# A change to a kernel

A Trainium2 kernel in raw Bass. Each change is traced through the code before it is run; then its result is given, and at the end why.

## The inputs

From the reference program:

~~~python
D_MODEL = 1024
BATCH = 1
SEQ = 512
DEPTH = 2
GRID_W = 64
CTX_LEN = 256
N_MIXERS = 2
RET_HEADS = 4
RET_QK_DIM = D_MODEL // RET_HEADS
RET_V_DIM = 2 * D_MODEL // RET_HEADS
RET_CHUNK = 128
DECAY_EXP_FWD = 5.0
DECAY_EXP_BWD = 5.5
ROPE_BASE = 10000.0
CONV_WIDTH = 3
FFN_HIDDEN = -(-8 * D_MODEL // (3 * 256)) * 256
N_RET_LAYERS = (DEPTH + N_MIXERS - 1) // N_MIXERS
N_CONV_LAYERS = DEPTH // N_MIXERS
EPS = 1e-6
DEPTH_2 = 1
CHUNK = 64
Q_BLOCK = 128
NORM_EPS = 1e-6
GDN_HEADS = 4
GDN_HEAD_DIM = 128
GDN_WIDTH = GDN_HEADS * GDN_HEAD_DIM
CONV_WIDTH_2 = 4
MLA_HEADS = 8
MLA_NOPE_DIM = 64
MLA_ROPE_DIM = 32
MLA_V_DIM = 64
MLA_Q_RANK = 256
MLA_KV_RANK = 128
MLA_WIDTH = MLA_HEADS * MLA_V_DIM
ROPE_THETA = 10000.0
MIX_WIDTH = GDN_WIDTH + MLA_WIDTH
D_FF = 4 * D_MODEL
IN_SIZES = (GDN_WIDTH, GDN_WIDTH, GDN_WIDTH, GDN_WIDTH, GDN_HEADS, GDN_HEADS,
            MLA_Q_RANK, MLA_KV_RANK, MLA_ROPE_DIM)
_drawn_inputs = setup_inputs
def setup_inputs(seed=0):
    out = dict(first_inputs(seed))
    for name, value in second_inputs(seed + 1).items():
        if name != "x":
            out[name + "_2"] = value
    return out
def setup_inputs(seed=0):
    import zlib
    import numpy as np
    out = dict(_drawn_inputs(seed))
    spreads = {}
    factors = {'norm_mix': 2.668, 'norm_ffn': 4.438, 'q_norm_2': 3.432}
    for name, (base, spread) in spreads.items():
        noise = np.random.default_rng([zlib.crc32(name.encode()), seed]).standard_normal(out[name].shape)
        drawn = base * np.exp(spread * noise) if base else spread * noise
        out[name] = __import__('jax').numpy.asarray(drawn.astype(out[name].dtype))
    for name, factor in factors.items():
        out[name] = (out[name] * factor).astype(out[name].dtype)
    return out
~~~

## The kernel

This version passes the check below. Parts that the changes do not touch are left out, as marked.

~~~python
from contextlib import ExitStack
import numpy as np
import concourse.bass as bass
from concourse import mybir
P = 128
D = 1024
KT = D // P
T = 512
TT = T // P
C = 256
CT = C // P
EPS = 1e-6
SLAB = 2048
RH = 4
RD = D // RH
RV = 2 * D // RH
RDT, RVT = RD // P, RV // P
# ... lines 18 to 20 left out
GRID_W = 64
FT = 22
FCH = (12, 10)
# ... lines 24 to 39 left out
RET = 0
FFN0 = RET + 8 * RH
CONV = FFN0 + FT + FT // 2
FFN1 = CONV + 16
# ... lines 44 to 46 left out
STAGES = ("ret", "ffn0", "conv", "ffn1", "mix", "all")
UPTO = "all"
ENDS = {"ret": FFN0 + 2, "ffn0": CONV, "conv": FFN1 + 2, "ffn1": MIX, "mix": FFN2 + 2, "all": N_SLABS}
# ... lines 50 to 57 left out
N_VEC = _at
F32 = mybir.dt.float32
F32R = mybir.dt.float32r
I32 = mybir.dt.int32
# ... lines 62 to 68 stand in the diff
        return STAGES.index(stage) <= done_at
    with ExitStack() as ctx:
        def sem(name):
            return ctx.enter_context(nc.semaphore(name))
        def sb(name, shape, dt=F32, scope=ctx):
            return scope.enter_context(nc.sbuf_tensor(name, shape, dt))
        PS = ctx.enter_context(nc.psum_tensor("PS", [P, 8, 512], F32))
        raw = sb("raw", [P, 2, SLAB])
        w_hi = sb("w_hi", [P, 2, SLAB], F32R)
        w_lo = sb("w_lo", [P, 2, SLAB], F32R)
        x = sb("x", [P, KT, T])
        vec = sb("vec", [P, N_VEC])
        silu_c = sb("silu_c", [P, KT, 2])
        mod = sb("mod", [P, 2 * 6 * KT])
        mod_ctx = sb("mod_ctx", [P, 2 * KT])
        gain = sb("gain", [P, 5, KT])
        ones = sb("ones", [P, P])
# ... lines 86 to 89 left out
        acc = sb("acc", [P, D])
        sq = acc[:, :].rearrange("p (two t) -> p two t", two=2)
        with ExitStack() as own:
            with ExitStack() as start:
                early_raw = sb("early_raw", [P, 4, SLAB], F32, start)
            act_hi = sb("act_hi", [P, KT, T], F32R, own)
# ... lines 96 to 111 stand in the diff
                rope = sb("rope", [P, 2 * (T // GRID_W + GRID_W)], F32, ret)
                pre = [rv[:, 2 * a:2 * a + 2, :].rearrange("p a b -> p (a b)") for a in range(3)]
                pre.append(rg[:, 0:2, :].rearrange("p a b -> p (a b)"))
                std_c, rstd_c = rs[:, 4, 0:C], rs[:, 5, 0:C]
                xc = rs[:, 0:4, :].rearrange("p a b -> p (a b)").rearrange("p (k t) -> p k t", k=KT)
            with ExitStack() as ffn:
                hid_hi = sb("hid_hi", [P, FCH[0], T], F32R, ffn)
                hid_lo = sb("hid_lo", [P, FCH[0], T], F32R, ffn)
# ... lines 120 to 122 left out
            early.close()
            with ExitStack() as mix:
                qkv = sb("qkv", [P, NCONV, T], F32, mix)
                gate = sb("gate", [P, GH, T], F32, mix)
# ... lines 127 to 200 left out
        pv_ready = sem("pv_ready")
        osq_ready = sem("osq_ready")
        osum_ready = sem("osum_ready")
        ostd_ready = sem("ostd_ready")
# ... lines 205 to 212 stand in the diff
        hid_hi_done = sem("hid_hi_done")
        hid_lo_done = sem("hid_lo_done")
        pads_zero = sem("pads_zero")
        conv_step = sem("conv_step")
# ... lines 217 to 224 left out
        unit_step = sem("unit_step")
# ... lines 226 to 338 left out
        GCOL, BETA, RK, EG, KBS, GL, KD, KDS, EGL, TMP = range(10)
        col = lambda i, c, h: cols[:, i, c, h:h + 1]
# ... lines 341 to 349 left out
        def _(sp):
            def load(n, j):
                sp.dma_start(raw[:, j, :], slabs[bass.ds(n, 1)].rearrange("o p n -> p (o n)")).then_inc(slab_landed[j], 16)
# ... lines 353 to 367 left out
        def _(pool):
            def load(n, j):
                pool.dma_start(ada_raw[:, j, :], ada[bass.ds(n, 1)].rearrange("o p n -> p (o n)")).then_inc(ada_landed[j], 16)
            for a in range(6):
                pool.dma_start(early_slab[a], ada[a]).then_inc(early_landed[a], 16)
# ... lines 373 to 378 left out
        def _(pe):
# ... lines 380 to 400 left out
            def gathered_sum(q, b=7):
                for k, part in ((5, std[:, :]), (6, sq[:, 0, :]), (7, sq[:, 1, :])):
                    pe.wait_ge(sq_ready, 8 * q + k + 1)
                    pe.wait_ge(sq_used, 8 * q + k)
                    pe.matmul(PS[:, b, :], ones[:, :], part, start=(k == 5), stop=(k == 7)).then_inc(sq_used, 1)
# ... lines 406 to 414 left out
            for j in range(2):
                for m in range(KT):
                    at = 2 * m + j
# ... lines 418 to 428 left out
            for j in range(2):
                for m in range(KT):
                    at = 2 * m + j
# ... lines 432 to 434 left out
            with pe.Fori(0, RH) as h:
# ... lines 436 to 480 left out
                for j in range(2):
# ... lines 482 to 487 left out
                    for e in range(0 if j else RVT):
                        pe.wait_ge(osq_ready, h * 4 + (e + 1))
                        mm = pe.matmul(bank(7), ones[:, :], rs[:, e, :], start=(e == 0), stop=(e == RVT - 1))
# ... lines 491 to 500 stand in the diff
                    for m in (1, 2, 3, 4, 6, 0, 7, 5):
                        if kk == 0 and m == 1:
# ... lines 503 to 510 stand in the diff
                pe.wait_ge(w_lo_done, n0 + 8)
                pe.wait_ge(ry_lo_done, h * 4 + 4)
                for s, m in enumerate(FIN):
                    for kk in range(2):
# ... lines 515 to 521 stand in the diff
                        if j == 0:
                            pe.wait_ge(act_silu, i * 2 + (seen + 2))
                            mm = tile_pair(n, 0, act, lo_ready, parts)
                        for m in range(2 if j else 0):
# ... lines 526 to 538 stand in the diff
                    pe.wait_ge(w_lo_done, i * 2 + (n + j + 1))
                    for kk in range(2):
# ... lines 541 to 548 stand in the diff
                pe.wait_ge(lo_done, seen)
                slab(0, 0, True)
                slab(0, 1)
                full, rest = divmod(tiles // 2, 2)
                last = full if rest else full - 1
                with pe.Fori(1, last) as i:
                    for j in range(2):
                        slab(i, j)
                if not rest:
                    slab(last, 0)
                j = 1 - rest
                pe.wait_ge(lo_done, seen + 2)
                pe.wait_ge(w_lo_done, n + tiles // 2)
                for s, b in enumerate(FIN):
                    for kk in range(2):
                        mm = product(bank(b), wcols(n + j, kk * D + b * P, kk * D + (b + 1) * P),
                                     part(tiles - 2 + kk), False, kk == 1)
# ... lines 566 to 582 stand in the diff
                with pe.Fori(0, 2) as i:
                    for j in range(2):
                        pe.wait_ge(w_lo_done, i * 2 + (n + j + 1))
                        for m in range(2):
# ... lines 587 to 589 left out
            def finish_two_turns(n, moving, ready, before, free, norm):
# ... lines 591 to 593 left out
                    tile_pair(n + j, 2 * (j % 2), moving, ready, before).then_inc(slab_done, 1)
                if norm:
                    gathered_sum(nth(norm))
            parts_of = lambda name: 8 * nth_split(name)
# ... lines 598 to 611 stand in the diff
                with pe.Fori(0, 3) as i:
                    for j in range(2):
                        pe.wait_ge(w_lo_done, i * 2 + (n + j + 1))
                        if j == 0:
                            pe.wait_ge(cvin_done, i * 4 + 2)
                            mm = tile_pair(n, 0, act, lo_ready, parts_of("pre2"))
# ... lines 618 to 647 left out
                for t in range(2 * GH):
                    pe.wait_ge(qsq_ready, t + 1)
                    for c in range(TT):
                        at = c * 2 * GH + t
# ... lines 652 to 730 left out
                pe.sem_inc(slab_done, 2)
# ... lines 732 to 820 left out
                for c in range(TT):
# ... lines 822 to 843 left out
                    pe.matmul(bank(3), ones[:, :], sq[:, c % 2, :], start=True, stop=True).then_inc(gss_ready, 1)
# ... lines 845 to 855 left out
            if has("all"):
                norm_sum(nth("ffn2"))
                n = FFN2
                seen = 0
                for c, tiles in enumerate(F2CH):
                    if c:
                        pe.wait_ge(f2_copied, 5)
                    with pe.Fori(0, tiles // 4) as i:
                        for j in range(2):
                            pe.wait_ge(w_lo_done, i * 2 + (n + j + 1))
                            if j == 0:
                                pe.wait_ge(relu_done, i * 4 + (seen + 2))
                                mm = tile_pair(n, 0, act, lo_ready, parts_of("ffn2"))
                            for m in range(2 if j else 0):
                                pe.wait_ge(relu_done, i * 4 + (seen + 2 * j + m + 1))
# ... lines 871 to 873 left out
                    seen += tiles
                    if c:
                        pe.wait_ge(f2_copied, KT)
                    down(n, tiles, hid2_hi, hid2_lo, h2_lo_done, seen, relu_done, seen + 4, "last" if c else None)
                    n += tiles // 2
        @block.scalar
        def _(act):
# ... lines 881 to 886 stand in the diff
            def after(n, i=0, step=2):
                act.wait_ge(slab_done, i * step + (n + 1))
                round_slab(n + 2, i, step)
            def square(q, k, src, width=T):
# ... lines 891 to 894 left out
                first = norms[q] in gathered and k == 0
                act.activation(std[:, :] if first else sq[:, k % 2, 0:width], src, ACT.Square).then_inc(sq_ready, 1)
            def squares(q, src, width=T, order=range(KT), made=None, before=0):
                for k, b in enumerate(order):
                    if made is not None:
# ... lines 900 to 909 left out
            act.sem_inc(act_silu, 2)
            act.sem_inc(hid_hi_done, 2)
            act.wait_ge(vec_landed, 16)
            for j, name in enumerate(("c", "c_ctx")):
                act.activation(silu_c[:, :, j], vec[:, VEC[name]:VEC[name] + KT], ACT.Silu).then_inc(silu_c_done, 1)
# ... lines 915 to 917 left out
            root(0, T, D)
            act.wait_ge(xc_landed, 16)
            squares(1, lambda k: xc[:, k, :], C)
            root(1, C, D, 6, std_c)
            act.dma_start(rope[:, :], rope1).then_inc(rope_landed, 16)
# ... lines 923 to 928 stand in the diff
            with act.Fori(0, RH) as h:
                after(0, h, 8)
                after(1, h, 8)
                act.activation(rk[:, :, T:T + C], PS[:, 4, :].rearrange("p (m t) -> p m t", m=RDT),
# ... lines 933 to 938 left out
                act.dma_start(toep[:, :], decay[bass.ds(h + 1, 1)].rearrange("o p n -> p (o n)")).then_inc(toep_landed, 16)
                act.wait_ge(pv_ready, h * 4 + 4)
                for e in range(RVT):
                    act.activation(rs[:, e, :], bank(BANK_O[e]), ACT.Square).then_inc(osq_ready, 1)
                for j in range(2):
                    after(4 + j, h, 8)
                    for m in range(2):
                        act.activation(rg[:, 2 * j + m, :], bank(BANK_G[2 * j + m]), ACT.Silu).then_inc(g_done, 1)
# ... lines 947 to 954 left out
            act.wait_ge(toep_landed, 16 * (RH + 1))
# ... lines 956 to 959 left out
            def up(n, tiles, seen, func=ACT.Silu):
                with act.Fori(0, tiles // 2) as i:
                    after(n, i)
                    for m in range(2):
                        act.wait_ge(hraw_ready, i * 2 + (seen + m + 1))
                        act.activation(sg[:, m, :], bank(m), func).then_inc(act_silu, 1)
                    after(n + 1, i)
                    for m in range(0 if func == ACT.Copy else 2):
                        act.wait_ge(hraw_ready, i * 2 + (seen + m + 3))
                        act.activation(hid_hi[:, bass.ds(i * 2 + m, 1), :].rearrange("p o t -> p (o t)"),
                                       hraw[:, m, :], ACT.Copy).then_inc(hid_hi_done, 1)
            def down(n, tiles):
                full, rest = divmod(tiles // 2, 2)
                with act.Fori(0, full - 1) as i:
                    after(n, i)
                    after(n + 1, i)
                for j in range(1 + rest):
                    after_static(n + 2 * full - 2 + j)
            def swiglu(n, seen):
                for c, tiles in enumerate(FCH):
                    up(n, tiles, seen)
                    n += tiles
                    seen += tiles
                    down(n, tiles)
                    n += tiles // 2
                    if c == 0:
                        after_static(n - 1)
            def norm(name, shift, last_slab, order=range(KT), made=None, before=0):
# ... lines 988 to 1030 left out
            if has("mix"):
                squares(nth("final"), x_tile, T, FIN, down_added, 24)
                root(nth("final"), T, D)
                act.wait_ge(slab_done, MIX)
                act.dma_start(con[:, :], consts).then_inc(con_landed, 16)
                act.dma_start(heads_c[:, :], per_head).then_inc(heads_landed, 16)
                act.dma_start(pos_i, positions).then_inc(pos_landed, 16)
# ... lines 1038 to 1042 left out
                with act.Fori(0, 3) as i:
# ... lines 1044 to 1049 left out
                    for c in range(4):
                        act.wait_ge(conv2_done, i * 4 + (c + 5))
                        act.activation(qkv[:, bass.ds(i * 4 + c, 1), :].rearrange("p o t -> p (o t)"), cv[:, c, :],
                                       ACT.Silu).then_inc(silu2_done, 1)
                for j in range(2):
                    after_static(n + 6 + j)
                    for m in range(2):
                        act.activation(gate[:, 2 * j + m, :], bank(2 * j + m), ACT.Silu).then_inc(gate2_done, 1)
# ... lines 1058 to 1105 left out
                def exps(h, t):
# ... lines 1107 to 1110 left out
                    act.activation(pr[t][:, 0:(t + 1) * P], PS[:, 2 + t, 0:(t + 1) * P], ACT.Exp, bias=small[:, 1, t:t + 1],
                                   scale=QK ** -0.5, accum_out=small[:, 2, t:t + 1]).then_inc(exp_done, 1)
# ... lines 1113 to 1132 left out
                for c in range(TT):
# ... lines 1134 to 1143 left out
                    for h in range(GH):
                        act.activation(kbg[:, c, hs(h)], PS[:, 5, hs(h)], ACT.Copy, scale=col(KBS, c, h)).then_inc(kvt_done, 1)
                        act.activation(k_at(h, c), PS[:, 5, hs(h)], ACT.Copy, scale=col(KDS, c, h)).then_inc(kvt_done, 1)
                        act.activation(v_at(h, c), PS[:, 6, hs(h)], ACT.Copy, scale=col(BETA, c, h)).then_inc(kvt_done, 1)
# ... lines 1148 to 1187 left out
            if has("all"):
                norm2("ffn2", x_tile, lambda k: act_hi[:, k, :], range(KT), post_done)
                n, seen = FFN2, 0
                for c, tiles in enumerate(F2CH):
                    with act.Fori(0, tiles // 4) as i:
                        for j in range(2):
                            after(n + j, i)
                            for m in range(2):
                                t = 2 * j + m
                                act.wait_ge(sqr_done, i * 4 + (seen + t + 1))
                                act.activation(sg2[:, m, :], bank(t), ACT.Relu).then_inc(relu_done, 1)
                            for m in range(2):
                                t = 2 * j + m
                                act.wait_ge(sqr_done, i * 4 + (seen + t + 3))
# ... lines 1202 to 1215 left out
        def _(dve):
            links = [0]
            def link(ins):
                links[0] += 1
                ins.then_inc(vchain, 1)
                dve.wait_ge(vchain, links[0])
            dve.memset(ones[:, :], 1.0).then_inc(consts_set, 1)
# ... lines 1223 to 1227 left out
            def norm_tail(name, src, g, shift, hi, lo, width, inverse=None):
# ... lines 1229 to 1233 left out
                def rest(k):
                    dve.wait_ge(hi_ready, 8 * q + k + 1)
                    dve.scalar_tensor_tensor(out=lo(k), in0=normed[:, k % 2, 0:width], scalar=shift(k),
                                             in1=hi(k).bitcast(F32), op0=ALU.add, op1=ALU.subtract).then_inc(lo_ready, 1)
# ... lines 1238 to 1245 left out
            def gather(name, k):
# ... lines 1247 to 1249 left out
                dve.tensor_tensor(std[:, :], std[:, :], sq[:, k % 2, :], ALU.add).then_inc(sq_used, 1)
            def make_gain(i, norm_col, scale):
                dve.scalar_tensor_tensor(out=gain[:, i, :], in0=scale, scalar=1.0, in1=vec[:, norm_col:norm_col + KT],
                                         op0=ALU.add, op1=ALU.mult).then_inc(gain_done, 1)
            def unit(i, parts=range(4)):
# ... lines 1255 to 1278 stand in the diff
            dve.wait_ge(silu_c_done, 2)
            for a in range(7):
                if a < 6:
                    dve.wait_ge(early_landed[a], 16)
                else:
                    dve.wait_ge(ada_landed[0], 32)
                for kk in range(2):
                    k = 2 * (a % 4) + kk
                    w = early_slab[a][:, kk * D:(kk + 1) * D]
                    for j in range(2):
                        to = pre[2 * (a // 4) + j]
                        step = (2 * a + kk) * 2 + j
                        if k == 0:
                            ins = dve.tensor_scalar(to, w, silu_c[:, 0, j:j + 1], None, ALU.mult)
                        else:
                            dve.wait_ge(pre_step, step - 1)
                            ins = dve.scalar_tensor_tensor(out=to, in0=w, scalar=silu_c[:, k, j:j + 1], in1=to,
                                                           op0=ALU.mult, op1=ALU.add)
                        ins.then_inc(pre_step, 1)
                dve.wait_ge(pre_step, 4 * (a + 1))
                if a in (0, 1, 6):
                    dve.sem_inc(ada_used, 1)
                if a in (3, 6):
                    dve.sem_inc(pre_ready, 1)
# ... lines 1303 to 1309 left out
            dve.tensor_tensor(both(mod), sums[:, :, :, 0], both(vec), ALU.add).then_inc(mod0_summed, 1)
            dve.tensor_tensor(both(mod_ctx), sums[:, :, :, 1], both(vec), ALU.add).then_inc(mod0_summed, 1)
# ... lines 1312 to 1314 left out
            dve.sem_inc(gain_done, 1)
            dve.wait_ge(gain_done, 3)
            dve.sem_inc(banks_free, 8)
# ... lines 1318 to 1333 left out
            def rotate(b, m, dst, count):
# ... lines 1335 to 1338 left out
                dve.tensor_tensor(grid(normed[0:64, 1, :]), grid(PS[64:128, b, :]), table(sin, m, 64, 128),
                                  ALU.mult).then_inc(rope_step, 1)
                dve.tensor_tensor(grid(normed[64:128, 1, :]), grid(PS[0:64, b, :]), table(sin, m, 0, 64),
                                  ALU.mult).then_inc(rope_read, 1)
# ... lines 1343 to 1348 stand in the diff
                dve.wait_ge(slab_done, n0 + 1)
                for m in range(RDT):
                    rotate(m, m, rq[:, m, :], h * 4 + m)
                rest_slab(n0 + 3, 1)
                dve.wait_ge(slab_done, n0 + 2)
                for m in range(RDT):
                    rotate(2 + m, m, rk[:, m, 0:T], h * 4 + (2 + m))
# ... lines 1356 to 1367 left out
                for e in range(RVT):
                    dve.tensor_tensor(rs[:, e, :], bank(BANK_O[e]), rstd[:, :], ALU.mult).then_inc(o_scaled, 1)
                for j in range(2):
                    for e in range(2 * j, 2 * j + 2):
                        dve.wait_ge(o_scaled, h * 4 + (e + 1))
                        dve.wait_ge(g_done, h * 4 + (e + 1))
                        dve.tensor_tensor(rs[:, e, :], rs[:, e, :], rg[:, e, :], ALU.mult).then_inc(ry_ready, 1)
                    for e in range(2 * j, 2 * j + 2):
# ... lines 1376 to 1385 stand in the diff
                    else:
                        dve.wait_ge(slab_done, n0 + 8)
                    dve.scalar_tensor_tensor(out=x[:, m, :], in0=bank(m), scalar=mod[:, mod_at(0, 2) + m:mod_at(0, 2) + m + 1],
                                             in1=x[:, m, :], op0=ALU.mult, op1=ALU.add).then_inc(banks_free, 1)
# ... lines 1390 to 1393 left out
            def up(n, tiles, seen, unit0=None, conv=False):
                with dve.Fori(0, tiles // 2) as i:
                    if unit0 is not None:
                        unit(i + unit0, (0, 1))
                    rest_slab(i * 2 + (n + 2), n)
                    if unit0 is not None:
                        unit(i + unit0, (2, 3))
                    dve.wait_ge(slab_done, i * 2 + (n + 2))
                    if conv:
                        for m in range(2):
                            dve.wait_ge(act_silu, i * 2 + (seen + m + 3))
                            dve.tensor_tensor(u[:, bass.ds(i * 2 + m, 1), 1:T + 1].rearrange("p o t -> p (o t)"),
                                              sg[:, m, :], bank(2 + m), ALU.mult).then_inc(hraw_ready, 1)
                    for m in range(0 if conv else 2):
                        dve.wait_ge(act_silu, i * 2 + (seen + m + 3))
                        dve.wait_ge(hid_lo_done, i * 2 + (seen + m + 1))
                        dve.tensor_tensor(hraw[:, m, :], sg[:, m, :], bank(2 + m), ALU.mult).then_inc(hraw_ready, 1)
                    rest_slab(i * 2 + (n + 3), n + 1)
                    for m in range(0 if conv else 2):
                        dve.wait_ge(hid_hi_done, i * 2 + (seen + m + 3))
                        t = bass.ds(i * 2 + m, 1)
# ... lines 1415 to 1422 stand in the diff
                    rest_slab(i * 2 + (n + 2), n)
                    rest_slab(i * 2 + (n + 3), n + 1)
                for j in range(1 + rest):
                    static_rest(n + 2 * full + j)
                for s, m in enumerate(FIN):
                    if s < KT - 1:
                        dve.wait_ge(tile_summed, (KT - 1) * lot + s + 1)
                    else:
                        dve.wait_ge(slab_done, n + tiles // 2)
                    at = mod_at(layer, 5) + m
                    ins = dve.scalar_tensor_tensor(out=x[:, m, :], in0=bank(m), scalar=mod[:, at:at + 1],
                                                   in1=x[:, m, :], op0=ALU.mult, op1=ALU.add)
                    ins.then_inc(x_final if last else down_added, 1)
                    if norm and 2 <= s <= 6:
                        gather(norm, s - 1)
            def swiglu(n, seen, layer, last, unit0=None):
                for c, tiles in enumerate(FCH):
                    up(n, tiles, seen, unit0 if c == 0 else None)
                    n += tiles
                    seen += tiles
                    down(n, tiles, layer, 2 * layer + c, last and c == len(FCH) - 1,
                         ("mix1", "final")[layer] if c and not last else None)
                    n += tiles // 2
# ... lines 1446 to 1451 stand in the diff
                norm_tail(name, lambda k: x[:, k, :], g(gi), lambda k: mod[:, at + k:at + k + 1],
                          lambda k: act_hi[:, k, :], lambda k: act_lo[:, k, :], T)
            if has("ffn0"):
                norm("ffn0", 2, VEC["norm_ffn"], 0, 4, 3)
                swiglu(FFN0, 0, 0, UPTO == "ffn0", RH)
            if has("conv"):
                dve.memset(u[:, :, 0], 0.0).then_inc(pads_zero, 1)
                dve.memset(u[:, :, T + 1], 0.0).then_inc(pads_zero, 1)
                norm("mix1", 3, VEC["norm_mix"] + KT, 1, 1, 0)
                static_rest(CONV + 1)
                dve.sem_inc(conv_y, 2)
                up(CONV, KT, FT, None, True)
                dve.wait_ge(hraw_ready, 2 + FT + KT)
                dve.wait_ge(pads_zero, 2)
                dve.sem_inc(conv_y, 2)
                dve.sem_inc(wout_added, 4)
                tap = lambda k, t: vec[:, bass.ds(t + (VEC["conv_w"] + k * KT), 1)]
                with dve.Fori(0, 2) as i:
                    for j in range(2):
                        n = CONV + 8 + j
                        for m in range(2):
# ... lines 1473 to 1475 left out
                            dve.wait_ge(hid_lo_done, i * 4 + (FT + c + 1))
                            dve.tensor_scalar(hraw[:, m, :], ut(0), tap(0, t), None, ALU.mult).then_inc(conv_step, 1)
                            dve.wait_ge(conv_step, i * 12 + (3 * c + 1))
                            dve.scalar_tensor_tensor(out=hraw[:, m, :], in0=ut(1), scalar=tap(1, t), in1=hraw[:, m, :],
                                                     op0=ALU.mult, op1=ALU.add).then_inc(conv_step, 1)
                            dve.wait_ge(conv_step, i * 12 + (3 * c + 2))
                            dve.scalar_tensor_tensor(out=hraw[:, m, :], in0=ut(2), scalar=tap(2, t), in1=hraw[:, m, :],
                                                     op0=ALU.mult, op1=ALU.add).then_inc(conv_step, 1)
# ... lines 1484 to 1488 left out
                        for m in range(2):
                            c = 2 * j + m
                            t = bass.ds(i * 4 + c, 1)
                            dve.wait_ge(hid_hi_done, i * 4 + (FT + c + 3))
                            dve.tensor_tensor(hid_lo[:, t, :].rearrange("p o t -> p (o t)"), hraw[:, m, :],
                                              hid_hi[:, t, :].rearrange("p o t -> p (o t)").bitcast(F32),
                                              ALU.subtract).then_inc(hid_lo_done, 1)
                        rest_slab(i * 2 + (n + 2), n)
                for j in range(4):
# ... lines 1498 to 1500 left out
                    for m in range(2):
                        k = 2 * j + m
                        at = mod_at(1, 2) + k
                        dve.scalar_tensor_tensor(out=x[:, k, :], in0=bank(k % 4), scalar=mod[:, at:at + 1], in1=x[:, k, :],
                                                 op0=ALU.mult, op1=ALU.add).then_inc(wout_added, 1)
# ... lines 1506 to 1513 left out
            if UPTO == "conv":
                dve.wait_ge(wout_added, 12)
                dve.sem_inc(x_final, KT)
# ... lines 1517 to 1537 left out
            def post(name, gain_name, done):
                g = vcol(gain_name)
                def add(k):
                    dve.wait_ge(post_step, base + k + 1)
                    dve.tensor_tensor(x[:, k, :], x[:, k, :], normed[:, k % 2, :], ALU.add).then_inc(done, 1)
# ... lines 1543 to 1553 left out
            if has("mix"):
                def final(k):
                    dve.scalar_tensor_tensor(out=x[:, k, :], in0=x[:, k, :], scalar=vcol("final_norm")(k), in1=rstd[:, :],
                                             op0=ALU.mult, op1=ALU.mult).then_inc(final_done, 1)
                dve.sem_inc(conv2_done, 4)
                dve.sem_inc(cvin_done, 4)
                dve.sem_inc(silu2_done, 4)
# ... lines 1561 to 1587 left out
                with dve.Fori(0, 3) as i:
                    for j in range(2):
                        rest_slab(i * 2 + (n + j + 2), n + j)
                        for m in range(2):
# ... lines 1592 to 1596 left out
                            for k in range(1, 4):
                                dve.wait_ge(conv2_step, i * 12 + (3 * c + k))
                                dve.scalar_tensor_tensor(out=cv[:, c, :], in0=cvin[:, c, k:k + T], scalar=taps(k, t), in1=cv[:, c, :],
                                                         op0=ALU.mult, op1=ALU.add).then_inc(conv2_step if k < 3 else conv2_done, 1)
# ... lines 1601 to 1606 left out
                dve.tensor_tensor(krope[64:96, :], normed[64:96, 0, :], normed[64:96, 1, :], ALU.add).then_inc(krope_done, 1)
                link(dve.tensor_copy(ab[:, :, :], PS[:, 0, 0:TT * 8].rearrange("p (t e) -> p t e", t=TT)))
                dve.sem_inc(ab_done, 1)
# ... lines 1610 to 1620 left out
                dve.scalar_tensor_tensor(out=cols[:, TMP, :, :], in0=cols[:, KD, :, :], scalar=-2.0, in1=cols[:, GL, :, :],
                                         op0=ALU.mult, op1=ALU.add).then_inc(soft1, 1)
# ... lines 1623 to 1639 left out
                def head_rope(h):
# ... lines 1641 to 1648 left out
                    dve.tensor_tensor(qh[64:96, h % 2, :], normed[64:96, 0, :], normed[64:96, 1, :], ALU.add).then_inc(qr_done, 1)
# ... lines 1650 to 1685 left out
                for c in range(TT):
# ... lines 1687 to 1691 left out
                    for h in range(GH):
                        dve.scalar_tensor_tensor(out=ex[:, hs(h)], in0=PS[:, 0, hs(h)], scalar=col(GCOL, c, h), in1=cc("causal"),
                                                 op0=ALU.subtract, op1=ALU.add).then_inc(eraw_done, 1)
# ... lines 1695 to 1698 left out
                    dve.sem_inc(kd_done, 1)
# ... lines 1700 to 1742 left out
                def out_norm(c):
                    at = oT[:, :, c * P:(c + 1) * P]
# ... lines 1745 to 1749 left out
                    dve.tensor_tensor(at, at, gate[:, :, c * P:(c + 1) * P], ALU.mult).then_inc(go_ready, 1)
# ... lines 1751 to 1755 left out
                for c in range(TT):
                    if c == 0:
                        dve.sem_inc(vn_done, 1)
# ... lines 1759 to 1761 left out
                    if c + 1 < TT:
# ... lines 1763 to 1765 left out
                        for h in range(GH):
                            if c == 0:
                                ins = dve.tensor_copy(state[:, h, :], PS[:, 2, hs(h)])
                            else:
                                ins = dve.scalar_tensor_tensor(out=state[:, h, :], in0=state[:, h, :], scalar=col(EGL, c, h),
                                                               in1=PS[:, 2, hs(h)], op0=ALU.mult, op1=ALU.add)
                            ins.then_inc(state_done, 1)
# ... lines 1773 to 1786 left out
            if has("all"):
                dve.sem_inc(relu_done, 4)
                dve.sem_inc(sqr_done, 2)
                dve.sem_inc(h2_lo_done, 2)
                norm_in("ffn2", x_tile, vcol("ffn_pre"), None)
                n, seen = FFN2, 0
                for c, tiles in enumerate(F2CH):
                    with dve.Fori(0, tiles // 4) as i:
                        for j in range(2):
                            for m in range(2):
                                t = 2 * j + m
                                dve.wait_ge(relu_done, i * 4 + (seen + t + 5))
                                dve.wait_ge(h2_lo_done, i * 4 + (seen + t + 1))
                                dve.tensor_tensor(hraw2[:, m, :], sg2[:, m, :], sg2[:, m, :], ALU.mult).then_inc(sqr_done, 1)
                            rest_slab(i * 2 + (n + j + 2), n + j)
                            for m in range(2):
                                t = 2 * j + m
                                dve.wait_ge(h2_hi_done, i * 4 + (seen + t + 1))
                                at = bass.ds(i * 4 + t, 1)
# ... lines 1806 to 1817 left out
                for s, b in enumerate(FIN):
# ... lines 1819 to 1822 left out
                    dve.tensor_tensor(facc[:, b, :], facc[:, b, :], bank(b), ALU.add).then_inc(f_done, 1)
# ... lines 1824 to 1827 left out
            if UPTO == "mix":
                dve.sem_inc(x_final, KT)
            if UPTO == "ret":
                dve.wait_ge(banks_free, 8 * (RH + 1))
                dve.sem_inc(x_final, KT)
# ... lines 1833 to 1843 left out
def rope1_table():
# ... lines 1845 to 1849 left out
    col = both * np.arange(GRID_W, dtype=np.float32)[None]
# ... lines 1851 to 1875 left out
    put("sign", np.where((r >= ROPE) & (r < ROPE + ROPE // 2), -1.0, 1.0))
    return tab.astype(np.float32)
def by_columns(w, c0):
# ... lines 1879 to 1884 stand in the diff
    out, t0 = [], 0
    for tiles in FCH:
        for t in range(t0, t0 + tiles, 2):
            out += [by_columns(w1, t * P), by_columns(w3, t * P)]
        out += [by_rows(w2, t * P) for t in range(t0, t0 + tiles, 2)]
        t0 += tiles
    return out
def slab_stream(a):
    out = []
    w, wo = a["ret_w_qkvg"][0], a["ret_w_o"][0]
    for h in range(RH):
        out += [by_columns(w, h * RD), by_columns(w, D + h * RD)]
        out += [value_slab(w, r, 2 * D + h * RV) for r in (0, 512)]
        out += [by_columns(w, 4 * D + h * RV + c) for c in (0, 256)]
        out += [by_rows(wo, h * RV + r) for r in (0, 256)]
# ... lines 1900 to 1921 left out
    for tiles in F2CH:
        out += [by_columns(a["w_up_2"][0], t * P) for t in range(t0, t0 + tiles, 2)]
        out += [by_rows(a["w_down_2"][0], t * P) for t in range(t0, t0 + tiles, 2)]
        t0 += tiles
    return np.stack(out)
def feature_major(t):
    return np.ascontiguousarray(t.T.reshape(-1, P, t.shape[0]).transpose(1, 0, 2))
def vector_table(a):
    rows = [a["ada_b"].reshape(-1), a["c"].reshape(-1), a["c_ctx"], a["norm_mix"].reshape(-1),
            a["norm_ffn"].reshape(-1), a["final_norm"], a["mix_pre_norm_2"][0], a["mix_post_norm_2"][0],
            a["ffn_pre_norm_2"][0], a["ffn_post_norm_2"][0], a["conv_w"][0].reshape(-1), a["conv_w_2"][0].reshape(-1),
            a["gdn_out_norm_2"][0], a["q_norm_2"][0], a["kv_norm_2"][0]]
    return np.ascontiguousarray(np.concatenate(rows).reshape(-1, P).T)
def kernel(**inputs):
    import concourse.bacc as _bacc
    from concourse.bass_utils import run_bass_kernel_spmd as _run
# ... lines 1938 to 1945 stand in the diff
        "decay": decay_tables(),
        "rope1": rope1_table(),
        "consts": constant_table(),
        "positions": np.ascontiguousarray(np.broadcast_to(a["positions_2"], (P, T))),
        "per_head": np.ascontiguousarray(np.broadcast_to(
# ... lines 1951 to 1956 left out
    build(nc, *args)
    r = _run(nc, [arrays], core_ids=[0])
    got = r.results[0]["out_t"]
    return np.ascontiguousarray(got.transpose(1, 0, 2).reshape(D, T).T)[None]
~~~

## The check

Each version is built for the chip and then run in the instruction-level simulator with its race detector on. The run must end, and the outputs must be finite and agree with the reference within bounds. A version can fail by a data race, a semaphore race, a deadlock, NaN or inf, wrong values, a read of memory that it has not written, or a refusal by the build. The simulator fills memory that was never written with NaN and refuses most reads of bytes that still belong to an earlier tile. The race detector takes semaphore waits and drains, with what follows from them, as order. Queue order serves between TensorE's matmuls and transposes, except in the row-tile case below; on another engine it does not order a compute instruction's write after an earlier compute instruction's read, whatever the distance. It also counts as data races, when nothing orders them, two engines on one PSUM bank and 32-partition quadrant, reads included; two matmuls from different row tiles of one tiling mode into one bank and quadrant; and two Pool instructions in which different Q7 cores both read or both write the same 16 partitions, the cores being counted from each operand's start partition. A wait on an engine's compute instruction covers its earlier compute instructions. Most reads of SBUF or PSUM bytes last written under another tensor's name are refused, padding included.

## Change 1, to the kernel above

~~~diff
--- before.py
+++ after.py
@@ -62,7 +62,7 @@
 ALU = mybir.AluOpType
 ACT = mybir.ActivationFunctionType
 AX = mybir.AxisListType
-def build(nc, slabs, ada, x_in, ctx_in, vecs, decay, rope1, consts, positions, per_head, out):
+def build(nc, slabs, ada, c_row, x_in, ctx_in, vecs, decay, rope1, consts, positions, per_head, out):
     done_at = STAGES.index(UPTO)
     n_slabs = ENDS[UPTO]
     def has(stage):
@@ -96,16 +96,18 @@
             act_lo = sb("act_lo", [P, KT, T], F32R, own)
             early = own.enter_context(ExitStack())
             ada_raw = sb("ada_raw", [P, 2, SLAB], F32, early)
+            silu_row = sb("silu_row", [P, D], F32, early)
             early_slab = [ada_raw[:, 0, :], ada_raw[:, 1, :]] + [early_raw[:, a, :] for a in range(4)]
             early_slab += early_slab[0:2]
             with ExitStack() as ret:
                 ctx_hi = sb("ctx_hi", [P, KT, C], F32R, ret)
                 ctx_lo = sb("ctx_lo", [P, KT, C], F32R, ret)
-                rq = sb("rq", [P, RDT, T], F32, ret)
-                rk = sb("rk", [P, RDT, T + C], F32, ret)
+                rqk = sb("rqk", [P, RDT * (2 * T + C)], F32, ret)
+                rq = rqk[:, 0:RDT * T].rearrange("p (m t) -> p m t", m=RDT)
+                rk = rqk[:, RDT * T:RDT * (2 * T + C)].rearrange("p (m t) -> p m t", m=RDT)
                 rv = sb("rv", [P, KEYT, RV], F32, ret)
                 rs = sb("rs", [P, KEYT, T], F32, ret)
-                rg = sb("rg", [P, RVT, T], F32, ret)
+                rg = rqk[:, 0:RVT * T].rearrange("p (e t) -> p e t", e=RVT)
                 ry_hi = sb("ry_hi", [P, RVT, T], F32R, ret)
                 ry_lo = sb("ry_lo", [P, RVT, T], F32R, ret)
                 toep = sb("toep", [P, TOEP_X + TOEP_C], F32, ret)
@@ -205,8 +207,8 @@
         ry_ready = sem("ry_ready")
         ry_hi_done = sem("ry_hi_done")
         ry_lo_done = sem("ry_lo_done")
-        acc_ready = sem("acc_ready")
-        unit_summed = sem("unit_summed")
+        row_landed = sem("row_landed")
+        row_done = sem("row_done")
         unit_done = sem("unit_done")
         act_silu = sem("act_silu")
         hraw_ready = sem("hraw_ready")
@@ -491,10 +493,6 @@
                     if j == 0:
                         mm.then_inc(osum_ready, 1)
                 pe.wait_ge(g_done, h * 4 + 2)
-                pe.wait_ge(acc_ready, h + 1)
-                for m in range(KT):
-                    mm = pe.matmul(PS[:, 5, m:m + 1], acc[:, m * P:(m + 1) * P], ones[:, 0:1], start=True, stop=True)
-                mm.then_inc(unit_summed, 1)
                 pe.wait_ge(w_lo_done, n0 + 7)
                 for kk in range(2):
                     pe.wait_ge(ry_lo_done, h * 4 + (kk + 1))
@@ -503,8 +501,6 @@
                             pe.wait_ge(o_scaled, h * 4 + 4)
                         if kk == 0 and m == 0:
                             pe.wait_ge(g_done, h * 4 + 4)
-                        if kk == 0 and m == 5:
-                            pe.wait_ge(unit_done, h + 1)
                         mm = product(bank(m), wcols(0, kk * D + m * P, kk * D + (m + 1) * P),
                                      (ry_hi[:, kk, :], ry_lo[:, kk, :]), kk == 0, False)
                 mm.then_inc(slab_done, 1)
@@ -515,7 +511,7 @@
                         mm = product(bank(m), wcols(1, kk * D + m * P, kk * D + (m + 1) * P),
                                      (ry_hi[:, 2 + kk, :], ry_lo[:, 2 + kk, :]), False, kk == 1)
                     mm.then_inc(head_summed if s < KT - 1 else slab_done, 1)
-            def up(n, tiles, seen, parts, units=0):
+            def up(n, tiles, seen, parts):
                 with pe.Fori(0, tiles // 2) as i:
                     for j in range(2):
                         pe.wait_ge(w_lo_done, i * 2 + (n + j + 1))
@@ -526,13 +522,7 @@
                             pe.wait_ge(hraw_ready, i * 2 + (seen + m + 1))
                             mm = out_tile(n + j, m, bank(2 * j + m), act)
                         mm.then_inc(slab_done, 1)
-                    if units:
-                        pe.wait_ge(acc_ready, i + (units + 1))
-                        for m in range(KT):
-                            mm = pe.matmul(PS[:, 4, m:m + 1], acc[:, m * P:(m + 1) * P], ones[:, 0:1],
-                                           start=True, stop=True)
-                        mm.then_inc(unit_summed, 1)
-            def down(n, tiles, h_hi, h_lo, lo_done, seen, banks, banks_seen, norm=None, unit4=False):
+            def down(n, tiles, h_hi, h_lo, lo_done, seen, banks, banks_seen, norm=None):
                 def part(t):
                     return tuple(h[:, bass.ds(t, 1), :].rearrange("p o t -> p (o t)") for h in (h_hi, h_lo))
                 def slab(i, j, first=False):
@@ -541,8 +531,6 @@
                         for b in (5, 6, 7, 0, 1, 2, 3, 4):
                             if first and kk == 0 and b == 0:
                                 pe.wait_ge(banks, banks_seen)
-                            if first and kk == 0 and b == 4 and unit4:
-                                pe.wait_ge(unit_done, 10)
                             mm = product(bank(b), wcols(n + j, kk * D + b * P, kk * D + (b + 1) * P),
                                          part(i * 4 + (2 * j + kk)), first and kk == 0, False)
                     mm.then_inc(slab_done, 1)
@@ -566,17 +554,16 @@
                     mm.then_inc(tile_summed if s < KT - 1 else slab_done, 1)
                 if norm:
                     gathered_sum(nth(norm))
-            def swiglu(n, seen, added, units, parts, norm):
+            def swiglu(n, seen, added, parts, norm):
                 for c, tiles in enumerate(FCH):
                     if c:
                         pe.wait_ge(down_added, added + 5)
-                    up(n, tiles, seen, parts, units if c == 0 else 0)
+                    up(n, tiles, seen, parts)
                     n += tiles
                     seen += tiles
                     if c:
                         pe.wait_ge(down_added, added + 8)
-                    down(n, tiles, hid_hi, hid_lo, hid_lo_done, seen, hraw_ready, seen + 2, norm if c else None,
-                         c == 0 and units > 0)
+                    down(n, tiles, hid_hi, hid_lo, hid_lo_done, seen, hraw_ready, seen + 2, norm if c else None)
                     n += tiles // 2
             hid = lambda t: (hid_hi[:, t, :], hid_lo[:, t, :])
             def two_turns(n, moving, free):
@@ -598,14 +585,14 @@
             if has("ffn0"):
                 pe.wait_ge(banks_free, 8 * (RH + 1))
                 norm_sum(nth("ffn0"))
-                swiglu(FFN0, 0, 0, RH, parts_of("ffn0"), "mix1" if has("conv") else None)
+                swiglu(FFN0, 0, 0, parts_of("ffn0"), "mix1" if has("conv") else None)
             if has("conv"):
                 up(CONV, KT, FT, parts_of("mix1"))
                 pe.wait_ge(act_silu, 2 + FT + KT)
                 two_turns(CONV + 8, act, conv_y)
                 finish_two_turns(CONV + 12, hid, hid_lo_done, FT + 2, wout_added, "ffn1" if has("ffn1") else None)
             if has("ffn1"):
-                swiglu(FFN1, FT + KT, 16, 0, parts_of("ffn1"), "final" if has("mix") else None)
+                swiglu(FFN1, FT + KT, 16, parts_of("ffn1"), "final" if has("mix") else None)
             if has("mix"):
                 norm_sum(nth("pre2"))
                 n = MIX
@@ -881,6 +868,7 @@
             act.dma_start(vec[:, :], vecs).then_inc(vec_landed, 16)
             act.dma_start(x[:, :, :], x_in).then_inc(x_landed, 16)
             act.dma_start(xc, ctx_in).then_inc(xc_landed, 16)
+            act.dma_start(silu_row[:, :], c_row).then_inc(row_landed, 16)
             def round_slab(n, i=0, step=2):
                 act.wait_ge(slab_landed[n % 2], i * (step * 8) + 16 * (n // 2 + 1))
                 act.activation(w_hi[:, n % 2, :], raw[:, n % 2, :], ACT.Copy).then_inc(w_hi_done, 1)
@@ -923,6 +911,8 @@
             act.dma_start(toep[:, :], decay[0]).then_inc(toep_landed, 16)
             round_slab(0)
             round_slab(1)
+            act.wait_ge(row_landed, 16)
+            act.activation(silu_row[:, :], silu_row[:, :], ACT.Silu).then_inc(row_done, 1)
             act.wait_ge(gain_done, 3)
             shifted(0, lambda k: mod[:, k:k + 1], lambda k: act_hi[:, k, :], T)
             shifted(1, lambda k: mod_ctx[:, k:k + 1], lambda k: ctx_hi[:, k, :], C)
@@ -1255,24 +1245,15 @@
                 for a in parts:
                     dve.wait_ge(ada_landed[a % 2], i * 32 + 16 * (2 + a // 2 + 1))
                     for kk in range(2):
-                        k = 2 * a + kk
+                        m = 2 * a + kk
                         w = ada_raw[:, a % 2, kk * D:(kk + 1) * D]
-                        if k == 0:
-                            ins = dve.tensor_scalar(acc[:, :], w, silu_c[:, 0, 0:1], None, ALU.mult)
-                        else:
-                            dve.wait_ge(unit_step, i * 9 + k)
-                            ins = dve.scalar_tensor_tensor(out=acc[:, :], in0=w, scalar=silu_c[:, k, 0:1],
-                                                           in1=acc[:, :], op0=ALU.mult, op1=ALU.add)
-                        ins.then_inc(unit_step, 1)
-                    dve.wait_ge(unit_step, i * 9 + (2 * a + 2))
+                        dve.scalar_tensor_tensor(out=w, in0=w, scalar=1.0, in1=silu_row[:, :], op0=ALU.mult, op1=ALU.mult,
+                                                 accum_out=mod[:, bass.ds(i * KT + (2 * KT + m), 1)]).then_inc(unit_step, 1)
+                    dve.wait_ge(unit_step, i * 8 + (2 * a + 2))
                     dve.sem_inc(ada_used, 1)
                 if 3 in parts:
-                    dve.sem_inc(unit_step, 1)
-                    dve.sem_inc(acc_ready, 1)
-            def unit_store(i, b, col):
-                dve.wait_ge(unit_summed, i + 1)
-                dve.tensor_tensor(mod[:, bass.ds(i * KT + col, KT)], PS[:, b, 0:KT], vec[:, bass.ds(i * KT + col, KT)],
-                                  ALU.add).then_inc(unit_done, 1)
+                    at = bass.ds(i * KT + 2 * KT, KT)
+                    dve.tensor_tensor(mod[:, at], mod[:, at], vec[:, at], ALU.add).then_inc(unit_done, 1)
             dve.sem_inc(hraw_ready, 2)
             dve.sem_inc(hid_lo_done, 2)
             dve.sem_inc(roped, 1)
@@ -1343,6 +1324,7 @@
                 dve.wait_ge(rope_step, count * 2 + 2)
                 dve.wait_ge(rope_read, count + 1)
                 dve.tensor_tensor(dst, normed[:, 0, :], normed[:, 1, :], ALU.add).then_inc(roped, 1)
+            dve.wait_ge(row_done, 1)
             with dve.Fori(0, RH) as h:
                 n0 = h * 8
                 rest_slab(n0 + 2, 0)
@@ -1376,10 +1358,9 @@
                         dve.wait_ge(ry_hi_done, h * 4 + (e + 1))
                         dve.tensor_tensor(ry_lo[:, e, :], rs[:, e, :], ry_hi[:, e, :].bitcast(F32),
                                           ALU.subtract).then_inc(ry_lo_done, 1)
-                    if j == 0:
-                        unit_store(h, 5, 2 * KT)
                 rest_slab(n0 + 7, 1)
                 rest_slab(n0 + 8, 0)
+                dve.wait_ge(unit_done, h + 1)
                 for s, m in enumerate(FIN):
                     if s < KT - 1:
                         dve.wait_ge(head_summed, h * (KT - 1) + (s + 1))
@@ -1415,8 +1396,6 @@
                         dve.tensor_tensor(hid_lo[:, t, :].rearrange("p o t -> p (o t)"), hraw[:, m, :],
                                           hid_hi[:, t, :].rearrange("p o t -> p (o t)").bitcast(F32),
                                           ALU.subtract).then_inc(hid_lo_done, 1)
-                    if unit0 is not None:
-                            unit_store(i + unit0, 4, 2 * KT)
             def down(n, tiles, layer, lot, last, norm=None):
                 full, rest = divmod(tiles // 2, 2)
                 with dve.Fori(0, full - 1) as i:
@@ -1446,6 +1425,7 @@
                     if c == 0:
                         static_rest(n + 1)
             def norm(name, gi, norm_col, layer, scale, shift):
+                dve.wait_ge(unit_done, RH if gi == 2 else 10)
                 make_gain(gi, norm_col, mod[:, mod_at(layer, scale):mod_at(layer, scale) + KT])
                 dve.wait_ge(gain_done, gi + 2)
                 at = mod_at(layer, shift)
@@ -1879,6 +1859,8 @@
     return w[:, c0:c0 + 256].reshape(KT, P, 256).transpose(1, 0, 2).reshape(P, SLAB)
 def by_rows(w, r0):
     return w[r0:r0 + 256].reshape(2, P, D).transpose(1, 0, 2).reshape(P, SLAB)
+def by_features(w, c0):
+    return w[:, c0:c0 + 256].T.reshape(2, P, D).transpose(1, 0, 2).reshape(P, SLAB)
 def value_slab(w, r0, c0):
     return w[r0:r0 + 512, c0:c0 + 512].reshape(4, P, 512).transpose(1, 0, 2).reshape(P, SLAB)
 def swiglu_slabs(w1, w3, w2):
@@ -1938,8 +1920,9 @@
     a = {k: np.asarray(v) for k, v in inputs.items()}
     arrays = {
         "slabs": slab_stream(a),
-        "ada": np.stack([by_rows(a["ada_w"][l][:, u * D:(u + 1) * D], r * 256)
+        "ada": np.stack([(by_rows if l == 0 and u < 2 else by_features)(a["ada_w"][l][:, u * D:(u + 1) * D], r * 256)
                          for l in range(2) for u in range(6) for r in range(4)]),
+        "c_row": np.ascontiguousarray(np.broadcast_to(a["c"], (P, D))),
         "x_t": feature_major(a["x"][0]),
         "ctx_t": feature_major(a["ctx"][0]),
         "vecs": vector_table(a),
~~~

### Trace

1. The diff in order.
- `build` gains `c_row`.
- `silu_row` [P, D] F32 (4096 B per partition) joins the `early` scope.
- `rq`, `rk` and `rg` become views of one tensor, `rqk`, of 2·(1024+256) = 2560 floats.
- Semaphores `acc_ready` and `unit_summed` go; `row_landed` and `row_done` come.
- PE, ret loop: the `acc` by `ones` matmuls into bank 5 and the `unit_done` wait before bank 5 go.
- PE `up`/`down`/`swiglu`: the unit matmuls into bank 4, the wait for 10 and the related arguments go.
- ACT: a DMA of `c_row` and an in-place Silu are added.
- DVE `unit`: one product with `accum_out` into a column of `mod`, then a bias add. `unit_store` and its calls go.
- DVE gains waits on `row_done`, `unit_done` h+1, and `unit_done` RH or 10.
- Host: `by_features` and the `c_row` array.

2. `c_row` plumbing. In `build` it follows `ada`, and in `arrays` it also follows `"ada"`. The lines that form `args` are left out; the order of the dictionary agrees with the signature. The array is `c` broadcast to (128, 1024), the shape of `silu_row`.

3. Space.
- Common part: four 16384 B buffers = 65536; `vec` has 96+8+8+16+16+8·5+24+48+1+2+1 = 260 columns = 1040; `silu_c` 64, `mod` 384, `mod_ctx` 64, `gain` 160, `ones` 512, `acc` 4096. If the omitted lines hold `std`, `rstd` and `normed` at 8192, the sum is 80048.
- Adding `act_hi`/`act_lo` (32768), `ada_raw` (16384) and `silu_row` (4096) gives 133296.
- Ret scope now: 16384+10240+12288+12288+16384+576 = 68160 plus `toep`. The total at ret lost 8192 for `rg` and gained 4096 for `silu_row`, so it is 4096 smaller than before.
- Ffn scope: 49152 plus `hraw`, `sg` and `u` at about 4096+4096+16448 gives 207088. The usable figure is about 208 KiB = 212992 B by the Trainium skill's SBUF size table. It fits, though the omitted lines keep the total approximate. The old ret scope, 205552 plus `toep`, already fitted.

4. Overlap inside `rqk`. `rq` is floats 0:1024, `rk` m=0 is 1024:1792, `rk` m=1 is 1792:2560, and `rg` is 0:2048. Does Silu into `rg` overwrite `rq`/`rk` while PE still reads them? ACT runs `act.wait_ge(pv_ready, h * 4 + 4)` before the squares and the Silu. At h=0 that is 4, the last PV product; scores precede PV on PE, whose queue order counts. Closed by that wait. The earlier DVE rotations are covered as well, since the scores needed them.

5. The other direction, head h to h+1. Does `rotate` write `rq` over `rg` still being read? The reads are DVE's `rs * rg` with `ry_ready`; order on DVE alone does not serve. DVE then does `wait_ge(ry_hi_done, h * 4 + (e + 1))`, and `ry_hi` is ACT's product of `ry_ready` data, so e=3 (value 4 at h=0, 16 at h=3) proves the read finished. The bytes' ACT writer is covered by `g_done`. ACT's context write `rk[:, :, T:T + C]` (floats 1536:1792 and 2304:2560) follows `after(1, h, 8)`, slab_done 8h+2. PE reached that only after `ry_lo_done` h*4+4 of the previous head. Ordered.

6. `pre[3]` is `rg[:, 0:2, :]`, now floats 0:1024, which is `rq`. DVE writes it in the startup loop and PE sums it. Could head 0's rotation overwrite it early? DVE consumes `sums` into `mod` and `mod_ctx` before the loop. Their PE waits are in omitted lines, but those sums derive from the very PE reads in question. ACT's first `rk` write starts at float 1536, outside. Slicing and merging (a b) is contiguous. Every byte keeps one tensor name, so no read under another name arises.

7. Shifted layout. `hid_hi` still covers ctx and the `rq`/`rk` bytes. `hraw`/`sg` now fall on the end of `rs` and on `ry_hi`; `u` falls on `ry_hi`, `ry_lo` and perhaps `toep`. `ry_hi`/`ry_lo` are last read by PE before the last ret `slab_done`, which the ffn writers wait past. The extra `toep` load is awaited by `act.wait_ge(toep_landed, 16 * (RH + 1))`, and `u` is written in conv, far downstream. In mix, `qkv` starts at the old address and covers `ada_raw`, `silu_row` and part of `hid_hi`. DVE's and ACT's mix work follows `slab_done` at MIX.

8. PE removal in ret. Bank 5 had been guarded by `unit_done` because `unit_store` read it; that reader is gone. Who else may hold bank 5 at its first product? The order is (1,2,3,4,6,0,7,5). By then PE has passed `o_scaled` h*4+4 at m=1 and `g_done` h*4+4 at m=0, so both output-bank and gate-bank readers are finished. In ffn0, bank 4 has no unit matmul now. Its previous readers are the ret accumulations, closed by `banks_free` 8*(RH+1). The semaphores `acc_ready` and `unit_summed` have no remaining printed use. `acc` lives on as `sq`, with fewer users.

9. `silu_row`. The DMA lands with `row_landed` 16; ACT waits and applies Silu in place; `row_done` becomes 1; DVE waits for it before the head loop, and `unit` is first called inside. ACT reaches the Silu after `round_slab(1)`, needing nothing from the head loop, so no cycle. Its bytes do not overlap `early_raw`, which lies under `act_hi`/`act_lo`.

10. The new DVE instruction: in0 is the F32 half slab, in1 `silu_row`, both in SBUF from partition 0, scalar 1.0, output in place over `w`. The Trainium skill's warning about inputs starting in different quadrants does not apply. It describes accumulator outputs; the exact accumulate of this instruction it does not say. The name and the two multiplies match a sum of products. In-place access is element for element.

11. Counts in `unit`. Eight increments per unit, waits i*8+(2a+2): unit 0 gives 2,4,6,8; unit 4 gives 34..40; unit 9 gives 74..80. The old ninth `sem_inc` is gone and the base is 8. After each wait `ada_used` rises once, so the refill follows both the read and the in-place write. `ada_landed` thresholds are untouched. The bias add follows the wait for 8(i+1), so all columns have landed.

12. Values. Column i*8+16+m: unit 0 writes 16..23 (layer 0, u=2), unit 9 writes 88..95, the end of the 96. `by_features` puts feature c0+kk*128+p in partition p with its 1024 inputs along the row. With c0 = a*256 the feature tile is m = 2a+kk, matching. Slabs for l=0, u<2 stay `by_rows`, as the startup loop and `mod_ctx` need; all ten later units are features. The result is silu(c)·W plus bias, in fp32.

13. Consumers of `mod`. Ret output waits `unit_done` h+1, after unit h (its call is in omitted lines, before this place since the old PE waited on its result). `norm("ffn0", 2, ...)` waits 4, units 0–3, u up to 5. `up` with 12 tiles makes six trips, units 4–9, and `3 in parts` holds in the second call, so the total is 10. `norm("mix1", 3, ...)` then waits 10, as does ffn1. No wait exceeds its supply. In these norms ACT's shift reads follow `y_ready`, which DVE increments after the wait.

14. Weighing. No fault is found. The riskiest new access is the Silu write to `rg` over `rq`/`rk`, closed by `pv_ready` h*4+4, with the return path closed by `ry_hi_done`. Residual doubt lies in omitted declarations and in the builder's handling of `accum_out` at a register-held column. The forecast is a pass.

Verdict before the run: it passes the check (chance of passing: 86 in 100).

### Result

The version passed the check. It also gave the right result on a Trainium2 chip.

## Why change 1 passed

A near version failed with a data race:

~~~text
RaceCondition: Single-core race (core 0)
WRITE(acc) without proper synchronization with prior op WRITE(acc) which is DVE instruction #97, but this WRITE is only synchronized with DVE instructions through #88.
Prior Instruction I-7790 : DVE TensorScalarPtr out=[dt.float32@acc_set:[[1024, 128], [1, 1024]], dt.float32@mod_set:R[DVE_tmp_7788][[96, 128], [1, 1]]] in=[dt.float32@ada_raw_set:[[4096, 128], [1, 1024]], 1, dt.float32@silu_row_set:[[1024, 128], [1, 1024]]] op0=AluOpType.mult reverse0=False op1=AluOpType.mult reverse1=False apply_transpose=False is_tensor_scalar_addr=False is_scalar_tensor_tensor=True is_tensor_tensor_scan=False negate_second_output=False  update:S[unit_step]++1
[cut]
~~~

From that version to this one:

~~~diff
--- before.py
+++ after.py
@@ -1247,6 +1247,6 @@
                     for kk in range(2):
                         m = 2 * a + kk
-                        dve.scalar_tensor_tensor(out=acc[:, :], in0=ada_raw[:, a % 2, kk * D:(kk + 1) * D], scalar=1.0,
-                                                 in1=silu_row[:, :], op0=ALU.mult, op1=ALU.mult,
+                        w = ada_raw[:, a % 2, kk * D:(kk + 1) * D]
+                        dve.scalar_tensor_tensor(out=w, in0=w, scalar=1.0, in1=silu_row[:, :], op0=ALU.mult, op1=ALU.mult,
                                                  accum_out=mod[:, bass.ds(i * KT + (2 * KT + m), 1)]).then_inc(unit_step, 1)
                     dve.wait_ge(unit_step, i * 8 + (2 * a + 2))
~~~

The place that could most easily break is the discarded product of the new multiply-and-accumulate. Each `a` issues two of them with no wait between; only after `kk` = 1 comes `dve.wait_ge(unit_step, i * 8 + (2 * a + 2))`. Here `w = ada_raw[:, a % 2, kk * D:(kk + 1) * D]` together with `out=w` keeps it right. The two products fall on columns 0 to 1023 and 1024 to 2047 of one slab, and the sums on two columns of `mod`. The same half is written again only after that wait, `dve.sem_inc(ada_used, 1)` and a newly landed load.

The near version sent every product to `out=acc[:, :]`. Its message names a `WRITE(acc)` against a prior `WRITE(acc)`, I-7790, DVE instruction #97, with order only through #88. The printed part of the message does not name the later instruction; the pair is likely `kk` = 0 and `kk` = 1 of one `a`, since the wait separates different `a`. The rule is the checker's: the message reports two writes to the same bytes with no synchronization between them, and queue order on DVE does not supply it, so two DVE writes to the same bytes need a wait or an explicit drain. The old code had `dve.wait_ge(unit_step, i * 9 + k)` there. The product in `acc` is never used as a result, so harm on the chip from this overlap is unlikely; not run.

The trace in hindsight. The forecast was right, but no step tests the two successive outputs of `kk` = 0 and 1. Step 11 comes nearest, closing the in-place write against the refill; step 12 places the sums in separate columns.

Step 7 is false: "`hid_hi` still covers ctx and the `rq`/`rk` bytes". With its assumed stacking, `hid_hi` ends at byte 24576 of the scope, while `rqk` runs from 16384 to 26624, so `hid_lo` covers the last 2048.

Steps 3, 5, 6, 7 and 13 rest partly on left-out lines or an assumed layout. The result settles the space, the `rqk` overlap, and the builder's acceptance of `accum_out` at a register-held column; the chip run supports the values.

To carry over. When a chained DVE computation becomes independent instructions with `accum_out` and the per-step wait goes, check where each discarded main output lands: two of them on the same bytes need a wait or an explicit drain, two on disjoint slices do not.
